# A change to a kernel

A Trainium2 kernel in raw Bass. Each change is traced through the code before it is run; then its result is given, and at the end why.

## The inputs

From the reference program:

~~~python
D_MODEL = 1024
BATCH = 1
SEQ = 512
DEPTH = 2
GRID_W = 64
CTX_LEN = 256
EPS = 1e-6
F_MIN = 1e-6
A_HEAD_DIM = 128
A_HEADS = D_MODEL // (2 * A_HEAD_DIM)
A_WIDTH = A_HEADS * A_HEAD_DIM
HGRN_CHUNK = 64
B_GROUPS = 4
B_WIDTH = D_MODEL - A_WIDTH
B_GROUP_DIM = B_WIDTH // B_GROUPS
B_CHUNK = 128
EV_IN = 5 * A_WIDTH + 2 * B_WIDTH
C_WIDTH = D_MODEL // 4
C_GROUPS = 4
C_GROUP_DIM = C_WIDTH // C_GROUPS
MLA_V_DIM = 128
MLA_HEADS = (D_MODEL - C_WIDTH) // MLA_V_DIM
MLA_NOPE = 128
MLA_ROPE = 64
MLA_QK = MLA_NOPE + MLA_ROPE
Q_LORA = 384
KV_LORA = 256
OD_IN = C_WIDTH + Q_LORA + KV_LORA + MLA_ROPE
ROPE_THETA = 10000.0
ATTN_BLOCK = 128
D_FF = 2816
CONV_W = 3
DEPTH_2 = 1
DN_HEADS = 8
DN_DK = 128
DN_DV = 128
DN_QK_WIDTH = DN_HEADS * DN_DK
DN_WIDTH = DN_HEADS * DN_DV
CONV_K = 4
CHUNK = 64
DIL_CONFIGS = ((128, 1), (512, 4), (2048, 16))
HEADS_PER_GROUP = 4
ATTN_HEADS = HEADS_PER_GROUP * len(DIL_CONFIGS)
ATTN_HEAD_DIM = 64
N_IN = sum(IN_SPLITS)
def setup_inputs(seed=0):
    out = dict(first_inputs(seed))
    for name, value in second_inputs(seed + 1).items():
        if name != "x":
            out[name + "_2"] = value
    return out
def setup_inputs(seed=0):
    import zlib
    import numpy as np
    out = dict(_drawn_inputs(seed))
    spreads = {}
    factors = {'ctx': 6.292,
     'norm_mix_w': 7.522,
     'norm_ffn_w': 6.319,
     'ev_onorm_w': 8.0,
     'ev_vnorm_w': 8.0,
     'ev_bs': 3.466,
     'od_qa_norm_w': 8.0,
     'od_w_qb': 2.769,
     'od_kva_norm_w': 8.0,
     'od_q_norm_w': 8.0,
     'od_k_norm_w': 8.0,
     'ffn_conv_b': 8.0,
     'norm_w_2': 7.359,
     'ada_b_2': 8.0,
     'a_log_2': 2.986,
     'dn_norm_w_2': 8.0,
     'final_norm_w_2': 2.781}
    for name, (base, spread) in spreads.items():
        noise = np.random.default_rng([zlib.crc32(name.encode()), seed]).standard_normal(out[name].shape)
        drawn = base * np.exp(spread * noise) if base else spread * noise
        out[name] = jnp.asarray(drawn.astype(out[name].dtype))
    for name, factor in factors.items():
        out[name] = (out[name] * factor).astype(out[name].dtype)
    return out
~~~

## The kernel

This version passes the check below. Parts that the changes do not touch are left out, as marked.

~~~python
import concourse.bass as bass
from concourse import mybir
from contextlib import ExitStack
F32 = mybir.dt.float32
F32R = mybir.dt.float32r
ALU = mybir.AluOpType
ACT = mybir.ActivationFunctionType
AX = mybir.AxisListType
P = 128
D = 1024
DT = D // P
CTX = 256
# ... lines 13 to 39 left out
    def keep_busy(self, out, n):
        for _ in range(n):
            self.nc.tensor.matmul(out, self.ident[:, :], self.ident[:, :], start=True, stop=True)
    def signals(self, stage, names):
        new = [self.nc.alloc_semaphore(f"{stage}_{n}") for n in names.split()]
        self.current = self.current + new
        return new
# ... lines 47 to 53 left out
def even(n, a, b):
    return [a + (k + 0.5) * (b - a) / n for k in range(n)]
def merged(*times):
    turns = [(at, t) for t, own in enumerate(times) for at in own]
    return [t for _, t in sorted(turns)]
def weave(order, *programs):
    for t in order:
        next(programs[t], None)
    for program_ in programs:
        for _ in program_:
            pass
class Side:
    def __init__(self, K, c, name, w_t, w_first, first, n, rows, scratch, bias, mod, buffers=None):
        nc = self.nc = K.nc
        self.w_t, self.w_first, self.first, self.n = w_t, w_first, first, n
        self.rows, self.scratch, self.bias, self.mod = rows, scratch, bias, mod
        self.vecs = rows.shape[1]
        self.raw, self.sum = buffers if buffers is not None else (
            c.enter_context(nc.sbuf_tensor(f"{name}_side_raw", [P, 2, D], F32)),
            c.enter_context(nc.sbuf_tensor(f"{name}_side_sum", [P, 2, self.vecs], F32)))
        loaded0, loaded1, self.summed, self.biased = K.signals(
            name, "side_loaded0 side_loaded1 side_summed side_biased")
        self.loaded = [loaded0, loaded1]
# ... lines 77 to 104 left out
        self.K, self.hi, self.lo, self.x, self.segs, self.scales, self.waits = K, hi, lo, x, segs, scales, waits
        self.first = []
        at = 0
        for a, b, scale, shift in segs:
# ... lines 109 to 117 left out
        pair, last = self.PAIR, self.first[-1]
# ... lines 119 to 122 left out
        order = [seg[3] for seg in self.segs] if len(self.segs) > 1 else [self.segs[0][3]] * 2
# ... lines 124 to 126 left out
        for wait in self.waits:
            dve.wait_ge(*wait)
        for out, weight, scale in self.scales:
            nc.vector.tensor_scalar(out, scale, 1.0, None, ALU.add).then_inc(self.one_more, 1)
        for n, (out, weight, scale) in enumerate(self.scales):
# ... lines 132 to 143 left out
        for first, (a, b, scale, shift) in zip(self.first, self.segs):
# ... lines 145 to 155 left out
        for first, (a, b, scale, shift) in zip(self.first, self.segs):
# ... lines 157 to 161 left out
    def __init__(self, K, c, name, w, n, kt, rhs_hi, rhs_lo, t0, T, on_act, on_dve, nxt, extra="", side=None,
                 rms_of=None, acc=None, after=None, split_turn=1, parts=1, then=1, ready=None, scaled=None,
                 makes=None, square=None, rms_ps=None):
        nc = K.nc
        self.K, self.name, self.w, self.n, self.kt, self.T, self.t0 = K, name, w, n, kt, T, t0
        self.nxt, self.side, self.rms_of, self.after, self.parts = nxt, side, rms_of, after, parts
# ... lines 168 to 192 left out
        self.slots = (n + 1) * kt
# ... lines 194 to 196 left out
        K.split_ahead = self.then
# ... lines 198 to 235 left out
        K, n = self.K, self.n
# ... lines 237 to 242 left out
        for _ in range(self.slots):
            yield
    def act(self, act):
        K, nc = self.K, self.K.nc
        def split(i):
            if i >= self.n + self.then:
                return
            g, width = self.tile(i)
            act.wait_ge(K.w_loaded[g % 2], 16 * (g // 2 + 1))
            for wait in self.matmuls_done(i - 2):
                act.wait_ge(*wait)
            nc.scalar.activation(K.whi[:, g % 2, 0:width], K.raw[:, g % 2, 0:width], ACT.Copy).then_inc(K.hi_done, 1)
# ... lines 255 to 281 left out
        K, nc = self.K, self.K.nc
        def split(i):
            if i >= self.n + self.then:
                return
            g, width = self.tile(i)
            dve.wait_ge(K.hi_done, g + 1)
            for wait in self.matmuls_done(i - 2):
                dve.wait_ge(*wait)
            nc.vector.tensor_tensor(K.wlo[:, g % 2, 0:width], K.raw[:, g % 2, 0:width],
                                    K.whi[:, g % 2, 0:width].bitcast(F32), ALU.subtract).then_inc(K.lo_done, 1)
# ... lines 292 to 318 left out
        K, nc = self.K, self.K.nc
# ... lines 320 to 375 left out
def product(K, name, w, n, kt, rhs_hi, rhs_lo, t0, T, on_act, on_dve, nxt, extra="", side=None, rms_of=None,
            busy=0):
# ... lines 378 to 400 left out
def copy_out(K, dst, func, others=()):
# ... lines 402 to 414 left out
def model_norm(K, name, x, t0, T, mods, hi=None, lo=None, plain=None, work=None,
               rows=None, given=True):
# ... lines 417 to 424 left out
        squared, total, logged, rooted, scaled, hi_done, rows_in = K.signals(
            name, "squared total logged rooted scaled hi_done rows_in")
# ... lines 427 to 493 left out
        last = g.K.nc.scalar.activation(dst[:, a:b], dst[:, a:b], ACT.Identity, bias=g.K.shift[:, i % 2, v:v + 1])
    last.then_inc(signal, 1)
def times_roots(g, dve, dst, i):
    K, nc = g.K, g.K.nc
# ... lines 498 to 513 left out
        self.K, self.T, self.conv_w, self.conv_b = K, T, conv_w, conv_b
# ... lines 515 to 613 left out
    def act(self, act):
        act.wait_ge(self.up, 1)
        self.nc.scalar.activation(self.lb[:, 1, :], self.lb[:, 0, :], ACT.Exp).then_inc(self.e_done, 1)
    def dve_first(self, dve):
        self.nc.vector.tensor_tensor(self.lb[:, 0, :], self.lb_cols, self.lb_cols, ALU.subtract).then_inc(self.up, 1)
    def dve(self, dve):
        nc, lb = self.nc, self.lb
        dve.wait_ge(self.e_done, 1)
        nc.vector.reciprocal(lb[:, 2, :], lb[:, 1, :]).then_inc(self.p_inv, 1)
        dve.wait_ge(self.p_inv, 1)
        nc.vector.tensor_tensor(lb[:, 2, :], lb[:, 1, :], lb[:, 2, :], ALU.mult).then_inc(self.p_done, 1)
        dve.wait_ge(self.p_done, 1)
        nc.vector.tensor_tensor(lb[:, 3, :], lb[:, 2, :], lb[:, 2, :], ALU.subtract).then_inc(self.lb_done, 1)
        dve.wait_ge(self.lb_done, 1)
        nc.vector.tensor_scalar(lb[:, 4, :], lb[:, 3, :], -1.0, 1.0, ALU.mult, ALU.add).then_inc(self.ready, 1)
# ... lines 629 to 633 left out
        self.K, self.A, self.x, self.cols, self.mod, self.scale = K, A, x, cols, mod, scale
# ... lines 635 to 637 left out
        G = self.GROUPS
# ... lines 639 to 646 left out
        K.split_ahead = 2
    def sp(self, sp):
        K, A = self.K, self.A
# ... lines 650 to 667 left out
        K, nc, x = self.K, self.nc, self.x
# ... lines 669 to 680 left out
        def split(g):
            act.wait_ge(K.w_loaded[g], 16)
            nc.scalar.activation(K.whi[:, g, 0:D], K.raw[:, g, 0:D], ACT.Copy).then_inc(K.hi_done, 1)
# ... lines 684 to 699 left out
        nc.scalar.activation(rstd, rstd, ACT.Exp, scale=-0.5).then_inc(self.rooted, 1)
# ... lines 701 to 711 left out
        K, nc, x, mod = self.K, self.nc, self.x, self.mod
# ... lines 713 to 747 left out
        def split(g):
            dve.wait_ge(K.hi_done, g + 1)
            nc.vector.tensor_tensor(K.wlo[:, g, 0:D], K.raw[:, g, 0:D], K.whi[:, g, 0:D].bitcast(F32),
                                    ALU.subtract).then_inc(K.lo_done, 1)
# ... lines 752 to 762 left out
        K, nc = self.K, self.nc
# ... lines 764 to 808 left out
    H = A_HEADS
# ... lines 810 to 818 left out
        scaled, floored, turned, v_back = K.signals("pj", "scaled floored turned v_back")
# ... lines 820 to 840 left out
        flow = Flow(K, c, "qvz", w, 4 * H, DT, h_hi, h_lo, 0, TOK, [(0, take)], [(1, forget)], nxt, side=side,
                    acc=acc, ready=[[(start.lo_done, k + 1)] for k in range(DT)])
# ... lines 843 to 864 left out
        order = merged(even(flow.slots, 0, flow.slots),
                       even(2 * n_chunks, (2 * H + 1) * DT, (4 * H - 1) * DT))
# ... lines 867 to 891 left out
        self.K, self.q, self.v, self.z, self.masks_in = K, q, v, z, masks_in
        H = A_HEADS
        self.NL = NL = len(JOINED)
        self.W = W = H * CHUNK
        self.steps, self.first = TOK // CHUNK, CTX // CHUNK
# ... lines 897 to 903 left out
        self.k, self.S, self.state = ([taken(f"{n}{d}", 1, work)[:, 0, :] for d in range(2)]
                                      for n in ("k", "S", "state"))
        self.kt = taken("kt", 1, work)[:, 0, :]
        self.eb_end = [c.enter_context(nc.sbuf_tensor(f"gl_eb_end{d}", [P, H], F32)) for d in range(2)]
        bank = [c.enter_context(nc.psum_tensor(f"gl_bank{m}", [P, 512], F32)) for m in range(4)]
# ... lines 909 to 950 left out
        nc, H, NL, W = self.nc, A_HEADS, self.NL, self.W
# ... lines 952 to 962 left out
        def sums(n):
            d = n % 2
            dve.wait_ge(self.logged, n + 1)
            for h in range(H):
                order = slice(None, None, -1) if d else slice(None)
                b = self.of_z(n)[:, h, order]
                last = nc.vector.tensor_tensor_scan(b, self.K.ones[:, :], b, 0.0, ALU.mult, ALU.add)
            last.then_inc(self.summed, 1)
# ... lines 971 to 1059 left out
        nc, NL = self.nc, self.NL
# ... lines 1061 to 1090 left out
        nc, H, NL = self.nc, A_HEADS, self.NL
# ... lines 1092 to 1151 left out
    TURNS = 12
    def __init__(self, K, c, ws_in, bs_in, weights, out, work, taken):
        nc = self.nc = K.nc
        self.K, self.out, self.weights, self.ws_in, self.bs_in = K, out, weights, ws_in, bs_in
# ... lines 1156 to 1180 left out
        at, _, width = f.banks[part]
# ... lines 1182 to 1196 left out
        nc, K, H = self.nc, self.K, self.HALF
# ... lines 1198 to 1225 left out
        nc, K, H = self.nc, self.K, self.HALF
# ... lines 1227 to 1267 left out
    def dve(self, dve):
        nc, H = self.nc, self.HALF
        for g in range(B_GROUPS):
            for _ in range(6):
                yield
            dve.wait_ge(self.rooted, g + 1)
            nc.vector.scalar_tensor_tensor(out=self.gb[g % 2], in0=self.gb[g % 2], scalar=self.weights[:, g:g + 1],
                                           in1=self.roots, op0=ALU.mult, op1=ALU.mult).then_inc(self.normed, 1)
            for _ in range(6):
                yield
def recurrence_and_mix(K, A, h_hi, h_lo, q, v, z, y_mlp, weights, x, nxt):
    nc = K.nc
    with ExitStack() as c:
# ... lines 1281 to 1293 left out
        flow = Flow(K, c, "uv", A["ev_uv"], 2 * B_GROUPS, DT, h_hi, h_lo, 0, TOK,
                    [(0, cm.gelus)], [(2, cm.gate)],
                    nxt, acc=[c.enter_context(nc.psum_tensor(f"uv_acc{j}", [P, 512], F32)) for j in range(3)], parts=2)
# ... lines 1297 to 1301 left out
        order = merged(flow_times, gl.times(0, 8, 14.3), mix_times)
# ... lines 1303 to 1318 left out
    TURNS = 8
    def __init__(self, K, c, o, g, weights, y_mlp, hi, lo):
        nc = self.nc = K.nc
        self.K, self.o, self.g, self.weights, self.y_mlp, self.hi, self.lo = K, o, g, weights, y_mlp, hi, lo
# ... lines 1323 to 1328 left out
        nc, H, o = self.nc, A_HEADS, self.o
# ... lines 1330 to 1349 left out
        nc, H, o = self.nc, A_HEADS, self.o
# ... lines 1351 to 1373 left out
    def pe(self, pe):
        nc, H = self.nc, A_HEADS
        for h in range(H):
            yield
            if h >= 2:
                pe.wait_ge(self.logged, h - 1)
            self.K.keep_busy(self.ps[h % 2][:, 0:P], (0, 8, 5, 3)[h])
            pe.wait_ge(self.squared, h + 1)
            for col, width in ((256, 256), (512, 512)):
                last = nc.tensor.matmul(self.ps[h % 2][:, col:col + width], self.K.ones[:, :],
                                        self.sq[:, h % 2, col - 256:col - 256 + width], start=True, stop=True)
            last.then_inc(self.total, 1)
            for _ in range(self.TURNS - 1):
                yield
def layer0(K, nc, A, x, x_back, col, cols, mods, mod0, scale1, y_hi, y_lo):
    E = Arena(nc, "st")
# ... lines 1390 to 1392 left out
    with ExitStack() as even_:
        def ev(n, shape, dt=F32, where=even_):
            return where.enter_context(nc.sbuf_tensor("ev_" + n, shape, dt))
        H = A_HEADS
# ... lines 1397 to 1449 left out
    raw, sums = E.at("side_raw", E.ROWS + 12 * D, [P, 2, D]), E.at("side_sum", E.ROWS + 20 * D, [P, 2, 2])
    K.shift = E.at("shift", E.ROWS + 20 * D + 32, [P, 2, 2])
# ... lines 1452 to 1458 left out
        rows_in, rows_done = K.signals("f0", "rows_in rows_done")
# ... lines 1460 to 1494 left out
        order = merged(*times, even(9, begin2 - 2 * t8l + 4, begin2 + 2 * t8))
# ... lines 1496 to 1544 left out
def program(nc, A, out, taps):
    with ExitStack() as ctx:
        K = Core(nc, ctx)
        K.ident = K.keep("ident", [P, P])
        K.ones = K.keep("ones", [P, P])
        K.ones64 = K.keep("ones64", [P, P])
        K.eps = K.keep("eps", [P, 1])
# ... lines 1552 to 1563 left out
        E = Arena(nc, "mid")
# ... lines 1565 to 1705 left out
    def act(self, act):
        nc, NT = self.nc, self.NT
        for m in range(2 * NT):
            yield
            act.wait_ge(self.by_channel, m + 1)
            nc.scalar.activation(self.chan[:, m, :], self.ps_c[:, 0:2 * P],
                                 ACT.Copy).then_inc(self.taken, 1)
        for f in range(2):
            for _ in range(NT):
                yield
            act.wait_ge(self.done, f + 1)
            nc.scalar.activation(self.hi[:, f, :], self.ps_y[:, :], ACT.Copy).then_inc(self.hi_done, 1)
        yield
        yield
    def dve(self, dve):
        for _ in range(3 * self.NT):
            yield
        for f in range(2):
            dve.wait_ge(self.hi_done, f + 1)
            self.nc.vector.tensor_tensor(self.lo[:, f, :], self.ps_y[:, :], self.hi[:, f, :].bitcast(F32),
                                         ALU.subtract).then_inc(self.lo_done, 1)
            for _ in range(self.NT if f == 0 else 2):
                yield
# ... lines 1729 to 1742 left out
    def pe(self, pe):
        pe.wait_ge(self.loaded, 32)
        for i, (tile, waits) in enumerate(self.jobs):
            for wait in waits:
                pe.wait_ge(*wait)
            if i:
                pe.wait_ge(self.by_sin, i)
            self.nc.tensor.matmul(self.ps[:, :], self.sw[:, :], tile, start=True, stop=True).then_inc(self.swapped, 1)
            for _ in range(self.TURNS):
                yield
    def dve(self, dve):
        nc = self.nc
        for i, (tile, waits) in enumerate(self.jobs):
            yield
            if i:
                dve.wait_ge(self.done, i)
            dve.wait_ge(self.swapped, i + 1)
            nc.vector.tensor_tensor(self.other[:, :], self.ps[:, :], self.tab[:, 1, :], ALU.mult).then_inc(self.by_sin, 1)
            nc.vector.tensor_tensor(tile, tile, self.tab[:, 0, :], ALU.mult).then_inc(self.by_cos, 1)
            yield
            dve.wait_ge(self.by_sin, i + 1)
            dve.wait_ge(self.by_cos, i + 1)
            nc.vector.tensor_tensor(tile, tile, self.other[:, :], ALU.add).then_inc(self.done, 1)
            yield
# ... lines 1767 to 1804 left out
class LatentAttention:
# ... lines 1806 to 1812 left out
        def sb(n, shape):
            return c.enter_context(nc.sbuf_tensor("la_" + n, shape, F32))
# ... lines 1815 to 1862 left out
    def dve(self, dve):
# ... lines 1864 to 1880 left out
        def lower(h):
# ... lines 1882 to 1919 left out
def layer1(K, nc, A, x, col, mods, scale2, od, y_hi, y_lo):
    with ExitStack() as odd:
        def sb(n, shape, dt=F32, where=odd):
            return where.enter_context(nc.sbuf_tensor("od_s_" + n, shape, dt))
# ... lines 1924 to 1933 left out
        with ExitStack() as c:
# ... lines 1935 to 1940 left out
            def keys(act, f, i, part):
# ... lines 1942 to 2012 left out
def late(K, nc, A, x, col, mods, scale2, mod2, y_hi, y_lo):
    E = Arena(nc, "late")
    pairs, rows = E.at("pairs", 0, [P, 3, LAT]), E.at("rows", 12 * LAT, [P, 1, D])
    raw, scratch = E.at("side_raw", 12 * LAT + 4 * D, [P, 2, D]), E.at("scratch", 12 * LAT + 12 * D, [P, D])
    sums = E.at("side_sum", 12 * LAT + 16 * D, [P, 2, 1])
# ... lines 2018 to 2023 left out
    with ExitStack() as c:
# ... lines 2025 to 2028 left out
        rows_in, rows_done = K.signals("f1", "rows_in rows_done")
# ... lines 2030 to 2066 left out
def layout1(np, I, A, blocks):
# ... lines 2068 to 2080 left out
    A["dft_c"] = np.concatenate([np.kron(np.eye(2), np.cos(a)), np.kron(np.eye(2), np.sin(a))],
                                axis=1).astype(np.float32)
# ... lines 2083 to 2096 left out
DN_HEADS = 8
NG = 2
GH = DN_HEADS // NG
DN_SCALE = float(P) ** -0.5
class NormPieces:
# ... lines 2102 to 2107 left out
    def act(self, act):
        for k in range(DT):
            act.wait_ge(self.scaled, k + 1)
            self.nc.scalar.activation(self.hi[:, k, :], self.work[:, k, :], ACT.Identity,
                                      bias=self.shift[:, k:k + 1]).then_inc(self.hi_done, 1)
    def dve(self, dve):
        nc = self.nc
        def lower(k):
# ... lines 2116 to 2129 left out
class Projections:
    def __init__(self, K, c, w, h_hi, h_lo, ab, dst, taps_w, a_log, dt_bias, by_token, nxt, ready):
# ... lines 2132 to 2134 left out
        def sb(n, shape):
            return c.enter_context(nc.sbuf_tensor("dq_" + n, shape, F32))
# ... lines 2137 to 2153 left out
    def take(self, act, f, i):
# ... lines 2155 to 2293 left out
def delta_projections(K, norm, w, h_hi, h_lo, ab, dst, taps_w, a_log, dt_bias, by_token, nxt):
    with ExitStack() as c:
        p = Projections(K, c, w, h_hi, h_lo, ab, dst, taps_w, a_log, dt_bias, by_token, nxt, norm.waits())
# ... lines 2297 to 2317 left out
class Fills:
    def __init__(self, full, empty, per_turn, emptied_per_turn=None):
        self.full, self.empty = full, empty
        self.per_turn, self.emptied = per_turn, emptied_per_turn or per_turn
    def wait_full(self, eng, turn, k):
        eng.wait_ge(self.full, turn * self.per_turn + k)
    def wait_empty(self, eng, turn, k):
        eng.wait_ge(self.empty, turn * self.emptied + k)
JOINS = (2, 4, 8, 16, 32, 64, 128)
def delta_rule(K, qkv, by_token, consts, join_masks, spare, cst, make_flow):
    nc = K.nc
    H, W, NL = DN_HEADS, GH * P, len(JOINS)
    TURNS = LAT // CHUNK
# ... lines 2331 to 2337 stand in the diff
        low, attn, grow, lowt, part, X, XT, kend, state = S
# ... lines 2339 to 2361 stand in the diff
            return colv.unsqueeze(2).to_broadcast([P, GH, P])
        def over_heads(m):
            return m.unsqueeze(1).to_broadcast([P, GH, P])
        def src(part_, G, s):
            return qkv[:, part_ * H + G * GH:part_ * H + (G + 1) * GH, s * CHUNK:(s + 1) * CHUNK]
        def one(part_, G, s, h):
            return qkv[:, part_ * H + G * GH + h, s * CHUNK:(s + 1) * CHUNK]
        def decay(G, s):
            return by_token[:, s, G * GH:(G + 1) * GH]
        def beta(G, s):
            return by_token[:, s, H + G * GH:H + (G + 1) * GH]
        def hc(h):
            return slice(h * P, (h + 1) * P)
        def in_order(begin, product_in, change, finish):
            def half(G, s, between):
                for n in range(1, NL):
                    product_in(G, s, n)
                    yield
                    for piece, o, so in between[2 * n - 2:2 * n - 1]:
                        piece(o, so)
                    yield
                    change(G, s, n)
# ... lines 2384 to 2407 stand in the diff
                sp.dma_start(cst, consts).then_inc(loaded, 16)
                sp.dma_start(joins[:, :, :], join_masks).then_inc(loaded, 16)
# ... lines 2410 to 2425 stand in the diff
                    nc.scalar.activation(attn[G][:, :], bank[G][1][:, :], ACT.Exp).then_inc(B[G].empty, 1)
                    Dk[G].wait_full(act, s, 1)
                    nc.scalar.activation(grow[G][:, :], bank[G][3][:, :], ACT.Exp).then_inc(Dk[G].empty, 1)
                def lower(G, s):
                    C[G].wait_full(act, s, 2)
# ... lines 2431 to 2447 stand in the diff
                    nc.vector.memset(state[G][:, :], 0.0).then_inc(turn_done[G], 1)
                dve.wait_ge(loaded, 32)
                def columns(G, s):
                    dve.wait_ge(turn_done[G], s + 1)
# ... lines 2452 to 2466 stand in the diff
                    C[G].wait_full(dve, s, 1)
                    nc.vector.tensor_tensor(low[G][:, :], low[G][:, :], bank[G][2][:, :],
                                            ALU.mult).then_inc(C[G].empty, 1)
                    C[G].wait_empty(dve, s, 1)
                    nc.vector.tensor_tensor(v3(low[G][:, :]), v3(low[G][:, :]), per_head(beta(G, s)),
                                            ALU.mult).then_inc(low2[G], 1)
                def queries(G, s):
                    dve.wait_ge(mask_q[G], s + 1)
                    Dk[G].wait_full(dve, s, 2)
                    nc.vector.tensor_tensor(attn[G][:, :], attn[G][:, :], bank[G][3][:, :],
                                            ALU.mult).then_inc(Dk[G].empty, 1)
                    Dk[G].wait_empty(dve, s, 1)
# ... lines 2479 to 2489 stand in the diff
                    nc.vector.tensor_tensor(src(2, G, s), v3(bank[G][3][:, :]), per_head(beta(G, s)),
                                            ALU.mult).then_inc(Dk[G].empty, 1)
# ... lines 2492 to 2523 stand in the diff
                    else:
# ... lines 2525 to 2530 stand in the diff
                                            ALU.mult).then_inc(C[G].empty, 1)
# ... lines 2532 to 2546 stand in the diff
                    last.then_inc(then, 1)
                def turn_over(out, t, then):
# ... lines 2549 to 2561 stand in the diff
                    each_head(bank[G][1], lambda h: g_after[G][:, h, :], lambda h: upto, B[G].full)
                    if G == 1 and s == 0:
# ... lines 2564 to 2570 stand in the diff
                    each_head(bank[G][3], lambda h: one(1, G, s, h), lambda h: one(0, G, s, h), Dk[G].full)
                def lower(G, s):
                    pe.wait_ge(low2[G], s + 1)
                    C[G].wait_empty(pe, s, 1)
                    turn_over(bank[G][2], lambda h: low[G][:, hc(h)], C[G].full)
                def keys(G, s):
                    Dk[G].wait_empty(pe, s, 2)
                    turn_over(bank[G][3], lambda h: one(1, G, s, h), Dk[G].full)
# ... lines 2579 to 2617 stand in the diff
                    elif s < TURNS - 1:
                        Dk[0].wait_empty(pe, s + 1, 4)
                    else:
                        pe.wait_ge(turn_done[0], TURNS + 1)
                    for h in range(GH):
                        nc.tensor.matmul(bank[G][2][:, hc(h)], state[G][:, hc(h)], grow[G][:, hc(h)], start=True,
                                         stop=False)
                        last = nc.tensor.matmul(bank[G][2][:, hc(h)], one(2, G, s, h), attn[G][:, hc(h)],
# ... lines 2626 to 2633 stand in the diff
        nc = self.nc = K.nc
        self.K, self.g, self.qkv, self.mask, self.o, self.lse = K, g, qkv, mask, out, lse
        self.NB = NB = LAT // P
        self.WB = 2 * P if g == 0 else P
        self.WS = WS = NB * self.WB
        self.slots = 2 * self.TURNS
        def sb(n, shape):
            return c.enter_context(nc.sbuf_tensor(f"da{g}_{n}", shape, F32))
        self.msk = sb("msk", [P, WS])
        self.qs, self.ks, self.vs, self.vt = (sb(n, [P, LAT]) for n in ("qs", "ks", "vs", "vt"))
        self.p, self.pt = sb("p", [P, 2, WS]), sb("pt", [P, 2, WS])
# ... lines 2645 to 2756 left out
    def pe(self, pe):
        nc, K, g, NB, WB = self.nc, self.K, self.g, self.NB, self.WB
        ident = K.ident[:, :]
        def block_of(t, b):
            return t[:, b * P:(b + 1) * P]
        for u in range(2):
# ... lines 2763 to 2771 left out
            for b in range(NB):
                first = b if g else max(b - 1, 0)
# ... lines 2774 to 2808 left out
            for b in range(NB):
                for r in range(2):
                    last = nc.tensor.matmul(self.ps_l[64 * r:64 * r + 64, b * P:(b + 1) * P], self.lrow[:, r, b, :],
                                            ident, start=True, stop=True)
# ... lines 2813 to 2900 left out
class NormedReadout:
# ... lines 2902 to 2912 left out
    def sums(self, i):
        return self.ps[:, (i % 6) * LAT:(i % 6 + 1) * LAT]
# ... lines 2915 to 2958 left out
    def dve(self, dve):
# ... lines 2960 to 2973 left out
        def lower(m):
# ... lines 2975 to 2989 left out
def second(K, nc, A, out, x, col, mods, scale1):
    with ExitStack() as body:
        def sb(n, shape, dt=F32, where=body):
            return where.enter_context(nc.sbuf_tensor("s2_" + n, shape, dt))
        E = Arena(nc, "s2")
# ... lines 2995 to 3005 left out
        with ExitStack() as dn:
            by_token = sb("by_token", [P, LAT // CHUNK, 2 * DN_HEADS], F32, dn)
# ... lines 3008 to 3039 left out
        with ExitStack() as at:
# ... lines 3041 to 3050 left out
            sig = sb("sig", [P, 2, LAT], F32, at)
# ... lines 3052 to 3077 left out
            def lower(dve, g, i):
# ... lines 3079 to 3082 left out
            with ExitStack() as c:
# ... lines 3084 to 3091 left out
                g3 = Flow(K, c, "pgb", A["gate_b"], DT, DT, h_hi, h_lo, 0, LAT, [(0, sigmoid), (2, upper)],
                          [(0, gate_b), (2, lower)], (A["w_out2"], DT), "used summed_up in_upper in_lower", acc=acc,
                          after=g2, then=2)
# ... lines 3095 to 3126 left out
def layout2(np, I, A, blocks):
# ... lines 3128 to 3136 left out
    for g in range(3):
        A[f"da{g}"] = blocks(at[:, 0:3, g].reshape(D, 768))
    A["da_z"] = blocks(at[:, 3].reshape(D, 768))
    A["gate_a"] = blocks(w[:, 7184:8208])
    A["gate_b"] = blocks(w[:, 8208:9232])
    A["proj_a"] = blocks(I["w_proj_a_2"][0])
    A["proj_b"] = blocks(I["w_proj_b_2"][0])
    A["w_out2"] = blocks(I["w_out_2"][0])
# ... lines 3145 to 3151 stand in the diff
    none = np.full((P, P), off)
    A["da_mask0"] = np.concatenate([m for b in range(4) for m in ((before if b else none), own)],
                                   axis=1).astype(np.float32)
    cls = np.where((r >= t) & (r % 4 == t % 4), 0, off)
    A["da_mask12"] = np.stack([np.tile(own, 4), np.tile(cls, 4)]).astype(np.float32)
def layout0(np, A):
    qg, vz = A["ev_qg"], A["ev_vz"]
    half = A_HEADS * P
# ... lines 3160 to 3259 left out
~~~

## The check

Each version is built for the chip and then run in the instruction-level simulator with its race detector on. The run must end, and the outputs must be finite and agree with the reference within bounds. A version can fail by a data race, a semaphore race, a deadlock, NaN or inf, wrong values, a read of memory that it has not written, or a refusal by the build. The simulator fills memory that was never written with NaN and refuses most reads of bytes that still belong to an earlier tile.

## Change 1, to the kernel above

~~~diff
--- before.py
+++ after.py
@@ -2331,7 +2331,7 @@
     with ExitStack() as c:
         def sb(n, shape):
             return c.enter_context(nc.sbuf_tensor("dr_" + n, shape, F32))
-        joins = sb("joins", [P, NL + 1, P])
+        joins = sb("joins", [P, NL, P])
         upto, after, upto_scaled = cst[:, 0, :], cst[:, 1, :], cst[:, 2, :]
         S = [[sb(f"{n}{G}", [P, W]) for G in range(NG)] for n in
              ("low", "attn", "grow", "lowt", "part", "x", "xt", "kend", "state")]
@@ -2339,23 +2339,25 @@
         XL = low
         g_rows = [spare[:, 0:GH, G * P:(G + 1) * P] for G in range(NG)]
         g_after = [spare[:, GH:2 * GH, G * P:(G + 1) * P] for G in range(NG)]
-        ecol = [sb(f"ecol{G}", [P, 3, GH]) for G in range(NG)]
-        bcol = [sb(f"bcol{G}", [P, GH]) for G in range(NG)]
+        ecol = sb("ecol", [P, 3, TURNS, H])
+        bcol = sb("bcol", [P, TURNS, H])
         shared = c.enter_context(nc.psum_tensor("dr_bank3", [P, 512], F32))
         bank = [[c.enter_context(nc.psum_tensor(f"dr_bank{n}{G}", [P, 512], F32)) for n in range(3)] + [shared]
                 for G in range(NG)]
         flow = make_flow(c, [c.enter_context(nc.psum_tensor("dr_acc", [P, LAT], F32))])
-        each = ("turn_done rows_in after_in bcol_done low1 low2 low3 xt1 x_first xt_first "
-                "part_done mask_q kb_done qd_done fullA emptyA fullB emptyB fullC emptyC fullD emptyD").split()
-        made = K.signals("dr", "loaded " + " ".join(f"{n}{G}" for G in range(NG) for n in each))
-        loaded = made[0]
-        sig = [made[1 + G * len(each):1 + (G + 1) * len(each)] for G in range(NG)]
-        (turn_done, rows_in, after_in, bcol_done, low1, low2, low3, xt1, x_first,
-         xt_first, part_done, mask_q, kb_done, qd_done) = [[sig[G][m] for G in range(NG)] for m in range(14)]
-        A = [Fills(sig[G][14], sig[G][15], NL + 2) for G in range(NG)]
-        B = [Fills(sig[G][16], sig[G][17], NL) for G in range(NG)]
-        C = [Fills(sig[G][18], sig[G][19], NL + 2) for G in range(NG)]
-        Dk = [Fills(sig[G][20], sig[G][21], 5, 4) for G in range(NG)]
+        each = ("turn_done rows_in after_in low1 low2 xt1 xt_first x_turned "
+                "part_done mask_q qd_done fullA emptyA fullB emptyB fullC emptyC fullD emptyD").split()
+        made = K.signals("dr", "loaded sums_done ecol_done bcol_done " +
+                         " ".join(f"{n}{G}" for G in range(NG) for n in each))
+        loaded, sums_done, ecol_done, bcol_done = made[0:4]
+        sig = [made[4 + G * len(each):4 + (G + 1) * len(each)] for G in range(NG)]
+        (turn_done, rows_in, after_in, low1, low2, xt1, xt_first, x_turned,
+         part_done, mask_q, qd_done) = [[sig[G][m] for G in range(NG)] for m in range(11)]
+        A = [Fills(sig[G][11], sig[G][12], NL + 1) for G in range(NG)]
+        B = [Fills(sig[G][13], sig[G][14], 3) for G in range(NG)]
+        C = [Fills(sig[G][15], sig[G][16], NL + 2) for G in range(NG)]
+        Dk = [Fills(sig[G][17], sig[G][18], 5, 4) for G in range(NG)]
+        TURNED = 5
         def v3(t):
             return t.rearrange("p (h t) -> p h t", h=GH)
         def per_head(colv):
@@ -2384,24 +2386,29 @@
                     yield
                     for piece, o, so in between[2 * n - 1:2 * n]:
                         piece(o, so)
-                    yield
+                    yield "changed"
             def ended(G, s):
                 return [(piece, G, s) for piece in finish]
             def begun(G, s):
                 return [(piece, G, s) for piece in begin]
             for piece in begin:
                 piece(0, 0)
-                yield
+                yield "begun"
             for s in range(TURNS):
                 yield from half(0, s, ([] if s == 0 else ended(1, s - 1)) + begun(1, s))
                 yield from half(1, s, ended(0, s) + ([] if s == TURNS - 1 else begun(0, s + 1)))
             for piece in finish:
                 piece(1, TURNS - 1)
-                yield
+                yield "finished"
         def nothing(G, s):
             pass
-        turns = sum(1 for _ in in_order([nothing] * 8, lambda G, s, n: None, lambda G, s, n: None, [nothing] * 3))
-        order = merged(even(turns, 0, turns), even(flow.slots, 0, turns))
+        turns = list(in_order([nothing] * 8, lambda G, s, n: None, lambda G, s, n: None, [nothing] * 2))
+        changed = [t for t, what in enumerate(turns) if what == "changed"]
+        first, last = 10, 8 + flow.kt
+        spread = flow.slots - first - last
+        slots = (even(first, -2, 8) + [changed[m * len(changed) // spread] + 0.9 for m in range(spread)]
+                 + even(last, len(turns) - 2.2, len(turns)))
+        order = merged(even(len(turns), 0, len(turns)), slots)
         with K.block() as block:
             @block.sync
             def _(sp):
@@ -2410,16 +2417,17 @@
                 weave([], flow.sp(sp))
             @block.scalar
             def _(act):
-                act.wait_ge(loaded, 32)
+                def all_decays(G, s):
+                    act.wait_ge(sums_done, 1)
+                    nc.scalar.activation(ecol[:, :, :, :].rearrange("p a s h -> p (a s h)"),
+                                         bank[0][0][:, 0:3 * TURNS * H], ACT.Exp).then_inc(ecol_done, 1)
                 def copies(G, s):
                     act.wait_ge(turn_done[G], s + 1)
                     nc.scalar.activation(g_rows[G], per_head(decay(G, s)), ACT.Copy).then_inc(rows_in[G], 1)
-                def column_decays(G, s):
+                    if G == 0 and s == 0:
+                        all_decays(G, s)
+                def decays_low(G, s):
                     A[G].wait_full(act, s, 1)
-                    nc.scalar.activation(ecol[G][:, :, :], bank[G][0][:, 0:3 * GH].rearrange("p (a h) -> p a h", a=3),
-                                         ACT.Exp).then_inc(A[G].empty, 1)
-                def decays_low(G, s):
-                    A[G].wait_full(act, s, 2)
                     nc.scalar.activation(low[G][:, :], bank[G][0][:, :], ACT.Exp).then_inc(A[G].empty, 1)
                 def decays(G, s):
                     B[G].wait_full(act, s, 1)
@@ -2431,17 +2439,12 @@
                     nc.scalar.activation(lowt[G][:, :], bank[G][2][:, :], ACT.Copy).then_inc(C[G].empty, 1)
                 def product_in(G, s, n):
                     A[G].wait_full(act, s, 2 + n)
-                    if n == 1:
-                        act.wait_ge(x_first[G], s + 1)
                     nc.scalar.activation(XL[G][:, :], bank[G][0][:, :], ACT.Copy).then_inc(A[G].empty, 1)
-                def w_out(G, s):
-                    A[G].wait_full(act, s, NL + 2)
-                    nc.scalar.activation(src(1, G, s), v3(bank[G][0][:, :]), ACT.Copy, scale=-1.0).then_inc(A[G].empty, 1)
                 def values_out(G, s):
-                    B[G].wait_full(act, s, NL)
+                    B[G].wait_full(act, s, 3)
                     nc.scalar.activation(src(2, G, s), v3(bank[G][1][:, :]), ACT.Copy).then_inc(B[G].empty, 1)
-                weave(order, in_order([copies, column_decays, decays, decays_low, lower, nothing, nothing, nothing],
-                                      product_in, lambda G, s, n: None, [w_out, values_out, nothing]), flow.act(act))
+                weave(order, in_order([copies, nothing, decays, decays_low, lower, nothing, nothing, nothing],
+                                      product_in, lambda G, s, n: None, [values_out, nothing]), flow.act(act))
             @block.vector
             def _(dve):
                 for G in range(NG):
@@ -2452,15 +2455,17 @@
                     nc.vector.tensor_tensor(g_after[G], over_heads(after), per_head(decay(G, s)),
                                             ALU.mult).then_inc(after_in[G], 1)
                 def beta_decayed(G, s):
-                    A[G].wait_empty(dve, s, 1)
-                    nc.vector.tensor_tensor(bcol[G][:, :], beta(G, s), ecol[G][:, 0, :],
-                                            ALU.mult).then_inc(bcol_done[G], 1)
+                    if G == 0 and s == 0:
+                        dve.wait_ge(ecol_done, 1)
+                        nc.vector.scalar_tensor_tensor(out=bcol[:, :, :], in0=by_token[:, :, H:2 * H], scalar=-1.0,
+                                                       in1=ecol[:, 0, :, :], op0=ALU.mult,
+                                                       op1=ALU.mult).then_inc(bcol_done, 1)
                 def mask_attn(G, s):
                     B[G].wait_empty(dve, s, 1)
                     nc.vector.tensor_tensor(v3(attn[G][:, :]), v3(attn[G][:, :]), over_heads(upto_scaled),
                                             ALU.mult).then_inc(mask_q[G], 1)
                 def mask_low(G, s):
-                    A[G].wait_empty(dve, s, 2)
+                    A[G].wait_empty(dve, s, 1)
                     nc.vector.tensor_tensor(v3(low[G][:, :]), v3(low[G][:, :]), over_heads(after),
                                             ALU.mult).then_inc(low1[G], 1)
                     dve.wait_ge(low1[G], s + 1)
@@ -2479,11 +2484,9 @@
                     nc.vector.scalar_tensor_tensor(out=v3(grow[G][:, :]), in0=src(0, G, s), scalar=DN_SCALE,
                                                    in1=v3(grow[G][:, :]), op0=ALU.mult, op1=ALU.mult).then_inc(qd_done[G], 1)
                 def keys(G, s):
-                    dve.wait_ge(bcol_done[G], s + 1)
                     Dk[G].wait_full(dve, s, 3)
-                    nc.vector.tensor_tensor(src(1, G, s), v3(bank[G][3][:, :]), per_head(bcol[G][:, :]),
-                                            ALU.mult).then_inc(kb_done[G], 1)
-                    nc.vector.tensor_tensor(v3(kend[G][:, :]), v3(bank[G][3][:, :]), per_head(ecol[G][:, 1, :]),
+                    nc.vector.tensor_tensor(v3(kend[G][:, :]), v3(bank[G][3][:, :]),
+                                            per_head(ecol[:, 1, s, G * GH:(G + 1) * GH]),
                                             ALU.mult).then_inc(Dk[G].empty, 1)
                 def values(G, s):
                     Dk[G].wait_full(dve, s, 4)
@@ -2492,32 +2495,31 @@
                 def part_of(G, n):
                     nc.vector.tensor_tensor(v3(part[G][:, :]), v3(lowt[G][:, :]), over_heads(joins[:, n, :]),
                                             ALU.mult).then_inc(part_done[G], 1)
+                def turned(G):
+                    nc.vector.transpose(X[G][:, :], XT[G][:, :]).then_inc(x_turned[G], 1)
                 def single_tokens(G, s):
-                    dve.wait_ge(low2[G], s + 1)
-                    nc.vector.tensor_tensor(v3(X[G][:, :]), v3(low[G][:, :]), over_heads(joins[:, NL, :]),
-                                            ALU.mult).then_inc(low3[G], 1)
                     C[G].wait_empty(dve, s, 2)
                     nc.vector.tensor_tensor(v3(XT[G][:, :]), v3(lowt[G][:, :]), over_heads(joins[:, 0, :]),
                                             ALU.mult).then_inc(xt1[G], 1)
                     part_of(G, 1)
-                    dve.wait_ge(low3[G], s + 1)
-                    nc.vector.tensor_tensor(v3(X[G][:, :]), over_heads(K.ident[:, :]), v3(X[G][:, :]),
-                                            ALU.subtract).then_inc(x_first[G], 1)
                     dve.wait_ge(xt1[G], s + 1)
                     nc.vector.tensor_tensor(v3(XT[G][:, :]), over_heads(K.ident[:, :]), v3(XT[G][:, :]),
                                             ALU.subtract).then_inc(xt_first[G], 1)
+                    dve.wait_ge(xt_first[G], s + 1)
+                    turned(G)
+                    if G == 0 and s == 0:
+                        dve.wait_ge(bcol_done, 1)
+                    A[G].wait_full(dve, s, 2)
+                    Dk[G].wait_empty(dve, s, 4)
+                    for h in range(GH):
+                        last = nc.vector.scalar_tensor_tensor(
+                            out=one(2, G, s, h), in0=bank[G][0][:, hc(h)],
+                            scalar=bcol[:, s, G * GH + h:G * GH + h + 1], in1=one(2, G, s, h), op0=ALU.mult, op1=ALU.add)
+                    last.then_inc(A[G].empty, 1)
                 def change(G, s, n):
                     if n < NL - 1:
                         A[G].wait_full(dve, s, 2 + n)
                         part_of(G, n + 1)
-                        B[G].wait_full(dve, s, n + 1)
-                        C[G].wait_full(dve, s, n + 2)
-                        if n == 1:
-                            dve.wait_ge(x_first[G], s + 1)
-                        else:
-                            B[G].wait_empty(dve, s, n)
-                        nc.vector.tensor_tensor(X[G][:, :], X[G][:, :], bank[G][1][:, :],
-                                                ALU.subtract).then_inc(B[G].empty, 1)
                     C[G].wait_full(dve, s, n + 2)
                     if n == 1:
                         dve.wait_ge(xt_first[G], s + 1)
@@ -2525,6 +2527,14 @@
                         C[G].wait_empty(dve, s, n + 1)
                     nc.vector.tensor_tensor(XT[G][:, :], XT[G][:, :], bank[G][2][:, :],
                                             ALU.subtract).then_inc(C[G].empty, 1)
+                    if n < TURNED:
+                        C[G].wait_empty(dve, s, n + 2)
+                        turned(G)
+                    elif n == TURNED:
+                        dve.wait_ge(x_turned[G], (s + 1) * TURNED)
+                        B[G].wait_full(dve, s, 2)
+                        nc.vector.tensor_tensor(X[G][:, :], X[G][:, :], bank[G][1][:, :],
+                                                ALU.subtract).then_inc(B[G].empty, 1)
                 def take(G, s):
                     C[G].wait_full(dve, s, NL + 2)
                     nc.vector.tensor_scalar(src(0, G, s), v3(bank[G][2][:, :]), 1.0, None,
@@ -2532,15 +2542,14 @@
                     Dk[G].wait_full(dve, s, 5)
                     for h in range(GH):
                         last = nc.vector.scalar_tensor_tensor(
-                            out=state[G][:, hc(h)], in0=state[G][:, hc(h)], scalar=ecol[G][:, 2, h:h + 1],
+                            out=state[G][:, hc(h)], in0=state[G][:, hc(h)],
+                            scalar=ecol[:, 2, s, G * GH + h:G * GH + h + 1],
                             in1=bank[G][3][:, hc(h)], op0=ALU.mult, op1=ALU.add)
                     last.then_inc(turn_done[G], 1)
                 weave(order, in_order([columns, beta_decayed, mask_attn, mask_low, queries, keys, values, single_tokens],
-                                      lambda G, s, n: None, change, [nothing, nothing, take]), flow.dve(dve))
+                                      lambda G, s, n: None, change, [nothing, take]), flow.dve(dve))
             @block.tensor
             def _(pe):
-                K.keep_busy(bank[1][2][:, 0:P], 10)
-                pe.wait_ge(loaded, 32)
                 def each_head(out, lhsT, rhs, then):
                     for h in range(GH):
                         last = nc.tensor.matmul(out[:, hc(h)], lhsT(h), rhs(h), start=True, stop=True)
@@ -2549,13 +2558,17 @@
                     for h in range(GH):
                         last = nc.tensor.transpose(out[:, hc(h)], t(h), K.ident[:, :])
                     last.then_inc(then, 1)
-                def sums(G, s):
+                def all_sums():
+                    pe.wait_ge(loaded, 32)
+                    for m, left in enumerate((upto, after, K.ones[:, :])):
+                        last = nc.tensor.matmul(bank[0][0][:, m * TURNS * H:(m + 1) * TURNS * H], left,
+                                                by_token[:, :, 0:H], start=True, stop=True)
+                    last.then_inc(sums_done, 1)
+                def overlaps(G, s):
                     pe.wait_ge(turn_done[G], s + 1)
-                    for m, left in enumerate((upto, after, K.ones[:, :])):
-                        last = nc.tensor.matmul(bank[G][0][:, m * GH:(m + 1) * GH], left, decay(G, s),
-                                                start=True, stop=True)
-                    last.then_inc(A[G].full, 1)
                     each_head(bank[G][2], lambda h: one(1, G, s, h), lambda h: one(1, G, s, h), C[G].full)
+                    if G == 0 and s == 0:
+                        all_sums()
                 def decays(G, s):
                     pe.wait_ge(rows_in[G], s + 1)
                     pe.wait_ge(after_in[G], s + 1)
@@ -2564,7 +2577,8 @@
                         Dk[0].wait_empty(pe, 0, 4)
                     each_head(bank[G][3], lambda h: g_rows[G][:, h, :], lambda h: upto, Dk[G].full)
                 def decays_low(G, s):
-                    A[G].wait_empty(pe, s, 1)
+                    if G == 0 and s == 0:
+                        pe.wait_ge(ecol_done, 1)
                     each_head(bank[G][0], lambda h: upto, lambda h: g_after[G][:, h, :], A[G].full)
                 def queries(G, s):
                     Dk[G].wait_empty(pe, s, 1)
@@ -2579,39 +2593,31 @@
                 def values(G, s):
                     Dk[G].wait_empty(pe, s, 3)
                     turn_over(bank[G][3], lambda h: one(2, G, s, h), Dk[G].full)
+                def old_state(G, s):
+                    A[G].wait_empty(pe, s, 1)
+                    each_head(bank[G][0], lambda h: one(1, G, s, h), lambda h: state[G][:, hc(h)], A[G].full)
                 def product_in(G, s, n):
                     pe.wait_ge(part_done[G], (NL - 1) * s + n)
-                    if n == 1:
-                        pe.wait_ge(x_first[G], s + 1)
-                        pe.wait_ge(xt_first[G], s + 1)
+                    if n <= TURNED:
+                        pe.wait_ge(x_turned[G], TURNED * s + n)
                     else:
-                        B[G].wait_empty(pe, s, n)
-                        C[G].wait_empty(pe, s, n + 1)
+                        B[G].wait_empty(pe, s, 2)
                     A[G].wait_empty(pe, s, n + 1)
                     each_head(bank[G][0], lambda h: part[G][:, hc(h)], lambda h: X[G][:, hc(h)], A[G].full)
                 def change(G, s, n):
                     A[G].wait_empty(pe, s, n + 2)
-                    if n == 1:
+                    C[G].wait_empty(pe, s, n + 1)
+                    each_head(bank[G][2], lambda h: XL[G][:, hc(h)], lambda h: XT[G][:, hc(h)], C[G].full)
+                    if n == TURNED:
                         B[G].wait_empty(pe, s, 1)
-                        C[G].wait_empty(pe, s, 2)
-                    if n < NL - 1:
                         each_head(bank[G][1], lambda h: XT[G][:, hc(h)], lambda h: XL[G][:, hc(h)], B[G].full)
-                    each_head(bank[G][2], lambda h: XL[G][:, hc(h)], lambda h: XT[G][:, hc(h)], C[G].full)
-                def w(G, s):
+                def new_values(G, s):
                     C[G].wait_empty(pe, s, NL + 1)
-                    pe.wait_ge(kb_done[G], s + 1)
-                    each_head(bank[G][0], lambda h: one(1, G, s, h), lambda h: XT[G][:, hc(h)], A[G].full)
-                def new_values(G, s):
-                    A[G].wait_empty(pe, s, NL + 2)
-                    Dk[G].wait_empty(pe, s, 4)
-                    for h in range(GH):
-                        nc.tensor.matmul(bank[G][1][:, hc(h)], XT[G][:, hc(h)], one(2, G, s, h), start=True,
-                                         stop=False)
-                        last = nc.tensor.matmul(bank[G][1][:, hc(h)], one(1, G, s, h), state[G][:, hc(h)],
-                                                start=False, stop=True)
-                    last.then_inc(B[G].full, 1)
+                    B[G].wait_empty(pe, s, 2)
+                    A[G].wait_empty(pe, s, 2)
+                    each_head(bank[G][1], lambda h: XT[G][:, hc(h)], lambda h: one(2, G, s, h), B[G].full)
                 def read_out(G, s):
-                    B[G].wait_empty(pe, s, NL)
+                    B[G].wait_empty(pe, s, 3)
                     pe.wait_ge(qd_done[G], s + 1)
                     if G == 0:
                         Dk[1].wait_empty(pe, s, 4)
@@ -2626,8 +2632,8 @@
                                                 start=False, stop=True)
                     last.then_inc(C[G].full, 1)
                     each_head(bank[G][3], lambda h: kend[G][:, hc(h)], lambda h: one(2, G, s, h), Dk[G].full)
-                weave(order, in_order([sums, decays, decays_low, queries, lower, keys, values, nothing], product_in,
-                                      change, [w, new_values, read_out]), flow.pe(pe))
+                weave(order, in_order([overlaps, decays, decays_low, queries, lower, keys, values, old_state], product_in,
+                                      change, [new_values, read_out]), flow.pe(pe))
 class Dilated:
     TURNS = 10
     def __init__(self, K, c, g, qkv, mask, out, lse):
@@ -3145,7 +3151,7 @@
     r, t = np.arange(P)[:, None], np.arange(P)[None, :]
     A["dr_consts"] = np.stack([r <= t, r > t, (r <= t) * DN_SCALE], axis=1).astype(np.float32)
     joins = [(r // n == t // n) & (r % n < n // 2) & (t % n >= n // 2) for n in JOINS]
-    A["dr_joins"] = np.stack(joins + [joins[0].T], axis=1).astype(np.float32)
+    A["dr_joins"] = np.stack(joins, axis=1).astype(np.float32)
     off = np.float32(-1e30)
     own = np.where(r >= t, 0, off)
     before = np.where(t >= r, 0, off)
~~~

### Trace

1. Hunks in diff order.
   - `joins` loses its last plane, NL+1 to NL; the host side drops `joins[0].T`.
   - `ecol` and `bcol` become one tile each, for all turns and heads.
   - The semaphore list changes: `sums_done`, `ecol_done` and `bcol_done` are single, and `x_turned` is new per group. A counts NL+1=8 fills per turn, B 3, C 9, Dk 5 full and 4 empty. `TURNED = 5`.
   - `in_order` yields labels; finish lists shrink to two pieces; slots are re-spread.
   - ACT: `all_decays` once; `w_out` is gone.
   - DVE: `beta_decayed` once; `turned` uses `nc.vector.transpose`; `single_tokens` corrects the values; `change` updates X by transpose for n<5 and by a subtract at n=5.
   - PE: `all_sums` once, `old_state` added, `change` reordered, `w` removed.

2. Joins. NL=7, and the planes read are `joins[:, 0, :]` and `joins[:, n, :]` for n=1..6. Plane 7 had only the removed X start as reader. Host and tile both have 7 planes. Closed.

3. One-time sums. Is `bank[0][0]` free when ACT reads it? PE writes three column blocks and increments `sums_done`; ACT waits `act.wait_ge(sums_done, 1)`, writes `ecol` and increments `ecol_done`. PE's first overwrite of that bank is `decays_low(0,0)`, which has `pe.wait_ge(ecol_done, 1)`. DVE waits `ecol_done` before forming `bcol`, and `bcol_done` before the first scalar use. Later `ecol` reads on DVE follow that wait. The constants are covered on PE by `pe.wait_ge(loaded, 32)` in `all_sums`, issued in the first piece. The column count 3*TURNS*H is at most 192 for a 64- or 128-token chunk, inside one bank of 512. These orders hold.

4. A counts per turn. Fulls: `decays_low` 1, `old_state` 2, `product_in` n=1..6 give 3..8. Empties: ACT exp 1, `single_tokens` 2, ACT XL copies 3..8. `product_in` waits empty n+1 (2 at n=1, 7 at n=6); readers wait full 2+n. The total of 8 equals NL+1.

5. C counts. Fulls: `overlaps` 1, `lower` 2, `change` 3..8, `read_out` 9. Empties: `mask_low` 1, the `lowt` copy 2, XT subtracts 3..8, `take` 9. `new_values` waits empty NL+1=8, the last subtract. They agree. B: decays 1, the n=5 product 2, `new_values` 3; empties are the attn exp, the X subtract and `values_out`. These agree as well.

6. Is the DVE transpose enough? The Trainium skill's VectorE page says it transposes only independent 32×32 blocks. XT starts with size-2 diagonal blocks, and `change` n=1,2,3,4 grows them to 4, 8, 16, 32. `turned` runs once in `single_tokens` and for n<5, so the last one sees diagonal blocks of 32 with zeros elsewhere. In-place block transposes give the true transpose. At n=5 the block becomes 64, so X is there updated by a matmul instead. `x_turned` grows by 1+4=5 per turn, and PE waits `TURNED * s + n`: 1 at n=1, 5 at n=5, 6 at s=1, n=1. Values and counts fit.

7. Value correction. `old_state` multiplies the unscaled keys by `state` into `bank[G][0]`, after A empty 1; `turn_done` was waited for in `overlaps`. DVE waits `A[G].wait_full(dve, s, 2)` and `Dk[G].wait_empty(dve, s, 4)`, then adds with scalar `bcol` = -beta·decay. The operands are one PSUM tensor and one SBUF tensor. PE reads the result in `new_values`, after `A[G].wait_empty(pe, s, 2)`. It is ordered.

8. X overwritten by `turned` at n=1..4: could PE still be reading X in `product_in` n? DVE has waited A full 2+n, which is incremented by that product's last matmul, so no. XT is read by `turned` after `C[G].wait_empty(dve, s, n + 2)`. The next XT write waits on C full n+3, which depends on XL from a product that waited `x_turned`. Safe for these n.

9. `change` at n=5 on PE. The new order is:
   `each_head(bank[G][2], lambda h: XL..., lambda h: XT..., C[G].full)`
   and then, under `if n == TURNED`, `B[G].wait_empty(pe, s, 1)` and
   `each_head(bank[G][1], lambda h: XT[G][:, hc(h)], lambda h: XL[G][:, hc(h)], B[G].full)`.
   The second set of four matmuls also reads XT, as the stationary operand. C full 7 is raised by the last matmul of the first set, before the second set has run.

10. DVE at n=5. It waits A full 7 and runs `part_of(G, 6)`. Next comes `C[G].wait_full(dve, s, n + 2)`, value 7, then `C[G].wait_empty(dve, s, n + 1)`, value 6, then `tensor_tensor(XT, XT, bank[G][2], subtract)`, which overwrites all 512 columns of XT. Only after it, in the `elif`, come the `x_turned` wait and `B[G].wait_full(dve, s, 2)`. Does anything before the XT write imply that the second matmuls are done? A full 7 comes from `product_in` 5 and C full 7 from the first set; both precede the reads. Of the signals that DVE waits for at n=5, B full 2 is the only one that follows them, and it is waited for too late. In the removed code the B product was issued before the C product, and DVE waited B full ahead of its updates; both protections are gone at this place.

11. Does PE hold DVE back the other way? PE's `B[G].wait_empty(pe, s, 1)` is the attn exp, long met, so PE starts the second set straight after the first while DVE starts its subtract on C full. The Trainium skill states that engines run in parallel and meet only through semaphores. So the read of XT and the write of XT are unordered, for G=0 and 1 in every turn. Should DVE win, the X update would also use the already updated XT.

12. Remaining places. XL is next overwritten by ACT after A full 8, issued later on PE than the second set; fine. `between` has 12 places for 2+8 pieces, so none is lost. No missing increment appears that would block earlier. The full slot schedule depends on `flow`, whose lines are left out, but both engines use the same order.

13. Weighing: counts, transposes and one-time sums hold. The n=5 XT write against PE's second XT read lacks any order on every schedule, so the race detector is expected to report it in the first turn of group 0. Wrong values would be secondary.

Verdict before the run: it fails with a data race (chance of passing: 4 in 100).

### Result

The version failed with a data race.

~~~text
RaceCondition: Single-core race (core 0)
WRITE(dr_xt0) without proper synchronization with prior op READ(dr_xt0) which is PE instruction #10360, but this WRITE is only synchronized with PE instructions through #10359.
Prior Instruction I-19721 :  PE Matmult wait:S[dr_emptyB0]>=1 out=[dt.float32@dr_bank10_set:[[512, 128], [1, 128]]] in=[dt.float32@dr_low0_set:[[512, 128], [1, 128]], dt.float32@dr_xt0_set:[[512, 128], [1, 128]]] start_tensor_calc=True stop_tensor_calc=True tile_size=(128, 128) tile_position=(0, 0) 
Current Instruction I-18960 : DVE TensorTensor wait:S[dr_emptyC0]>=6 out=[dt.float32@dr_xt0_set:[[512, 128], [1, 512]]] in=[dt.float32@dr_xt0_set:[[512, 128], [1, 512]], dt.float32@dr_bank20_set:[[512, 128], [1, 512]]] op=AluOpType.subtract  update:S[dr_emptyC0]++1
~~~

## Trying a fix

Steps 9 and 10 found this fault. PE #10360, waiting `dr_emptyB0` >= 1, reads `dr_xt0` in the `TURNED` product; the DVE subtract of the current instruction is covered only through #10359. A repair can put `B[G].wait_full(dve, s, 2)` ahead of that subtract, for both groups.

~~~diff
--- before.py
+++ after.py
@@ -2526,4 +2526,6 @@
                     else:
                         C[G].wait_empty(dve, s, n + 1)
+                    if n == TURNED:
+                        B[G].wait_full(dve, s, 2)
                     nc.vector.tensor_tensor(XT[G][:, :], XT[G][:, :], bank[G][2][:, :],
                                             ALU.subtract).then_inc(C[G].empty, 1)
@@ -2533,5 +2535,4 @@
                     elif n == TURNED:
                         dve.wait_ge(x_turned[G], (s + 1) * TURNED)
-                        B[G].wait_full(dve, s, 2)
                         nc.vector.tensor_tensor(X[G][:, :], X[G][:, :], bank[G][1][:, :],
                                                 ALU.subtract).then_inc(B[G].empty, 1)
~~~

B full 2 is raised by the last matmul that reads the old XT, so the subtract now follows all four reads, and X is still updated after the same wait. No count changes. PE needs only B empty 1 and earlier A and C fills for that product, so the moved wait closes no cycle. The transpose arithmetic and the left-out slot schedule could still hide a second fault, but the printed orders and counts hold, so a pass is likely. Chance of passing: 88 in 100.

The patched version passed the check.

The run confirms that with `B[G].wait_full(dve, s, 2)` ahead of the XT subtract the check passes; the patched version was not run on a chip. This cures the fault. It gives up only the overlap of that subtract with the second set, which was the race. "earlier A and C fills" is false: PE waits `A[G].wait_empty(pe, s, n + 2)` and `C[G].wait_empty(pe, s, n + 1)`, which are empties. Issuing the B set ahead of the C set on PE at `n == TURNED` would order the write too, since C full would then follow both sets.

## Why change 1 failed

The rule is the Trainium skill's: engines run in parallel and are ordered only by semaphores, and a fill orders only what precedes it on PE. Before the change the B product stood first for every n < NL - 1, so C full covered it too, and DVE also waited for B full before either update. A chip could overwrite XT while PE still reads it; this was not run.

The trace in hindsight. The verdict before the run was right. Steps 9 to 11 decided it, and the message confirms that pair for group 0. Step 12 leaves the unseen flow lines open, and step 3 allowed for two chunk sizes: the printed `CHUNK = 64` is the reference program's, while `src(0, G, s)` must match `v3(grow[G][:, :])`, which is P = 128 wide per head; the sums fit one bank either way. The failing run does not settle the counts of steps 4 and 5, but the patched version leaves them as they are and passes.

To carry over. When a change adds or reorders matmul sets in one PE step, check that some wait the overwriting engine makes before its write is met only after the last set that reads the buffer, not merely after the set whose result it consumes.
